# A change to a kernel

A Trainium2 kernel in Tile for eight cores. Each change is traced through the code before it is run; then its result is given, and at the end why.

## The inputs

From the reference program:

~~~python
D_MODEL = 1024
BATCH = 1
SEQ = 512
DEPTH = 2
GRID_W = 64
CTX_LEN = 256
EPS = 1e-6
N_MOD = 9
D_FF = 2816
D_CONV = 512
CONV_W = 3
MLA_HEADS = 8
MLA_NOPE = 64
MLA_ROPE = 32
MLA_V = 64
MLA_Q_RANK = 256
MLA_KV_RANK = 128
MLA_SCALE = (MLA_NOPE + MLA_ROPE) ** -0.5
ROPE_BASE = 10000.0
Q_BLOCK = 128
EVEN_Q_START = 3 * D_CONV
EVEN_KV_START = EVEN_Q_START + MLA_Q_RANK
D_EVEN_IN = EVEN_KV_START + MLA_KV_RANK + MLA_ROPE
D_EVEN_OUT = D_CONV + MLA_HEADS * MLA_V
HGRN_HEADS = 8
HGRN_EXPAND = 128
D_HGRN = HGRN_HEADS * HGRN_EXPAND
HGRN_SCALE = HGRN_EXPAND ** -0.5
HGRN_CHUNK = 64
D_ODD_IN = 5 * D_HGRN
N_EVEN = (DEPTH + 1) // 2
N_ODD = DEPTH // 2
kernel_name = "hybrid_conv_mla_hgrn2_macaron_dit"
_drawn_inputs = setup_float32
def setup_float32(seed: int = 0) -> dict:
    key = jax.random.key(0)
    ks = jax.random.split(key, 22)
    def nrm(k, shape, scale=1.0):
        return jax.random.normal(k, shape, jnp.float32) * scale
    def w(k, shape, fan_in, scale=1.0):
        return nrm(k, shape, scale * fan_in ** -0.5)
    def gain(k, shape):
        return 1.0 + nrm(k, shape, 0.02)
    return {
        "x": nrm(ks[0], (BATCH, SEQ, D_MODEL)),
        "c": nrm(ks[1], (BATCH, D_MODEL)),
        "ctx": nrm(ks[2], (BATCH, CTX_LEN, D_MODEL)),
        "c_ctx": nrm(ks[3], (D_MODEL,)),
        "ada_w": w(ks[4], (DEPTH, D_MODEL, N_MOD * D_MODEL), D_MODEL, 0.5),
        "ada_b": nrm(ks[5], (DEPTH, N_MOD * D_MODEL), 0.02),
        "norm_g": gain(ks[6], (DEPTH, 3, D_MODEL)),
        "ffn_w1": w(ks[7], (DEPTH, 2, D_MODEL, D_FF), D_MODEL),
        "ffn_w3": w(ks[8], (DEPTH, 2, D_MODEL, D_FF), D_MODEL),
        "ffn_w2": w(ks[9], (DEPTH, 2, D_FF, D_MODEL), D_FF),
        "even_w_in": w(ks[10], (N_EVEN, D_MODEL, D_EVEN_IN), D_MODEL),
        "even_conv_w": w(ks[11], (N_EVEN, CONV_W, D_CONV), CONV_W),
        "mla_q_norm_g": gain(ks[12], (N_EVEN, MLA_Q_RANK)),
        "mla_w_uq": w(ks[13], (N_EVEN, MLA_Q_RANK, MLA_HEADS * (MLA_NOPE + MLA_ROPE)), MLA_Q_RANK),
        "mla_kv_norm_g": gain(ks[14], (N_EVEN, MLA_KV_RANK)),
        "mla_w_ukv": w(ks[15], (N_EVEN, MLA_KV_RANK, MLA_HEADS * (MLA_NOPE + MLA_V)), MLA_KV_RANK),
        "even_w_out": w(ks[16], (N_EVEN, D_EVEN_OUT, D_MODEL), D_EVEN_OUT),
        "odd_w_in": w(ks[17], (N_ODD, D_MODEL, D_ODD_IN), D_MODEL),
        "hgrn_lb_logits": nrm(ks[18], (DEPTH, 2, D_HGRN), 0.1),
        "hgrn_g_norm_g": gain(ks[19], (N_ODD, HGRN_EXPAND)),
        "odd_w_out": w(ks[20], (N_ODD, D_HGRN, D_MODEL), D_HGRN),
        "final_norm_g": gain(ks[21], (D_MODEL,)),
    }
def setup_float32(seed=0):
    import zlib
    import numpy as np
    out = dict(_drawn_inputs(seed))
    spreads = {}
    factors = {'ctx': 4.694,
     'norm_g': 3.933,
     'mla_q_norm_g': 23.147,
     'mla_kv_norm_g': 24.458,
     'hgrn_lb_logits': 3.88,
     'hgrn_g_norm_g': 54.945,
     'final_norm_g': 7.603}
    for name, (base, spread) in spreads.items():
        noise = np.random.default_rng([zlib.crc32(name.encode()), seed]).standard_normal(out[name].shape)
        drawn = base * np.exp(spread * noise) if base else spread * noise
        out[name] = __import__('jax').numpy.asarray(drawn.astype(out[name].dtype))
    for name, factor in factors.items():
        out[name] = (out[name] * factor).astype(out[name].dtype)
    return out
def setup_inputs():
    return {k: jnp.asarray(v).astype(jnp.bfloat16) for k, v in setup_float32(0).items()}
~~~

## The kernel

This version passes the check below.

~~~python
import numpy as np
import ml_dtypes
import concourse.bass as bass
from concourse import mybir
dt = mybir.dt
ALU = mybir.AluOpType
AF = mybir.ActivationFunctionType
AX = mybir.AxisListType
F32, F16, BF, FR, I32 = dt.float32, dt.float16, dt.bfloat16, dt.float32r, dt.int32
GROUPS = [list(range(8))]
EPS = 1e-6
MLA_SCALE = 96 ** -0.5
HG_SCALE = 128 ** -0.5
def input_shard_spec():
    C = ("core_a", "core_b", "hbm")
    return {
        "ffn_w1": (None, None, None, C),
        "ffn_w3": (None, None, None, C),
        "ffn_w2": (None, None, C, None),
        "even_conv_w": (None, None, C),
        "mla_w_uq": (None, None, C),
        "mla_w_ukv": (None, None, C),
        "odd_w_out": (None, C, None),
        "hgrn_lb_logits": (None, None, C),
    }
def _rope():
    inv = (10000.0 ** (-np.arange(8, dtype=np.float32) / 8)).astype(np.float32)
    tok = np.arange(512)
    ang = np.stack([(tok // 64)[:, None] * inv, (tok % 64)[:, None] * inv], 1).astype(np.float32)
    c = np.repeat(np.cos(ang)[:, :, None, :], 2, 2).reshape(512, 32)
    s = np.repeat(np.sin(ang)[:, :, None, :], 2, 2).reshape(512, 32)
    q = np.zeros((64, 768), np.float32)
    q[0:32, 0:512] = c.T
    q[32:64, 0:512] = s.T
    q[0:32, 512:] = 1.0
    return q
def _masks():
    s = np.arange(128)[:, None]
    t = np.arange(128)[None]
    same = (s // 64) == (t // 64)
    return np.stack([same & (s <= t), same & (s >= t)], 1).astype(np.uint16)
def kernel(tc, ins, outs):
    nc = tc.nc
    V, A, T, SP = nc.vector, nc.scalar, nc.tensor, nc.sync
    pid = SP.partition_id()
    eye = np.eye(128, dtype=np.float32)
    qtab_d = nc.inline_tensor(_rope(), name="qtab_d")
    mask_d = nc.inline_tensor(_masks(), name="mask_d")
    idh_d = nc.inline_tensor(eye.astype(np.float16), name="idh_d")
    idb_d = nc.inline_tensor(eye.astype(ml_dtypes.bfloat16), name="idb_d")
    with tc.sbuf_pool(name="cst", bufs=1) as C, tc.sbuf_pool(name="wt", bufs=1) as W, \
            tc.sbuf_pool(name="act", bufs=1) as P, tc.sbuf_pool(name="wk", bufs=2) as K, \
            tc.psum_pool(name="pm", bufs=1) as PM:
        def ps_mm(tag="mm"):
            return PM.tile([128, 512], F32, name=tag, tag=tag, bufs=2 if tag == "mm" else 3)
        def ps_st(shape, d=F32):
            return PM.tile(shape, d, name="st", tag="st", bufs=3)
        def ps_ys():
            return PM.tile([128, 8, 32], F32, name="ys", tag="st", bufs=3)
        def mx(shape, d=F32):
            return PM.tile(shape, d, name="mx", tag="mx", bufs=3)
        last = [None]
        clk = [0.0]
        def mm(out, lhsT, rhs, start, stop):
            last[0] = T.matmul(out, lhsT=lhsT, rhs=rhs, start=start, stop=stop)
            n = 1
            for d in out.shape[1:]:
                n *= d
            clk[0] += max(n * 0.000513, 0.03) + (0.2 if lhsT.dtype == FR else 0.0)
            return last[0]
        def dep(later, earlier):
            tc.add_manual_dep(later.ins, earlier.ins.name,
                              mybir.DependencyInfo(mybir.DependencyClass.Sync, mybir.DependencyReason.DATA), reason="pace")
        def ld(out, in_):
            d = SP.dma_start(out=out, in_=in_)
            if last[0] is not None:
                dep(d, last[0])
            return d
        Q, ev, tasks = [], {}, []
        next_load = [0.0]
        def run():
            while tasks:
                if Q and clk[0] >= next_load[0]:
                    Q.pop(0)()
                    next_load[0] = clk[0] + 1.4
                best = None
                for t in tasks:
                    w = t[1]
                    at = w if isinstance(w, float) else ev.get(w)
                    if at is None:
                        continue
                    if at <= clk[0]:
                        best = t
                        break
                if best is None:
                    ats = [t[1] if isinstance(t[1], float) else ev.get(t[1]) for t in tasks]
                    ats = [a for a in ats if a is not None] + ([next_load[0]] if Q else [])
                    if not ats:
                        raise RuntimeError("nothing to emit: " + str([t[1] for t in tasks]))
                    clk[0] = max(clk[0], min(ats))
                    continue
                try:
                    w = next(best[0])
                    best[1] = clk[0] + w if isinstance(w, (int, float)) else w
                except StopIteration:
                    tasks.remove(best)
        def add(*gens):
            tasks.extend([g, 0.0] for g in gens)
        def done(name, delay=0.0):
            ev[name] = clk[0] + delay
        def gather(dst, src, pat, stream, kind="repeat"):
            with tc.collective(replica_groups=GROUPS, shared_outs=[dst], sems=1, stream=stream) as cc:
                inc = cc.remote_dma_broadcast_einops(dst, src, remote_sem=cc.sems[0], **{kind: pat})
                cc.wait_inc(cc.sems[0], inc, acquire=[dst])
        cc_ = C.tile([128, 2, 8], BF, name="cc_")
        A.dma_start(out=cc_[:, 0, :], in_=ins["c"][0, :].rearrange("(p k) -> p k", k=8))
        A.dma_start(out=cc_[:, 1, :], in_=ins["c_ctx"].rearrange("(p k) -> p k", k=8))
        idb = C.tile([128, 128], BF, name="idb")
        A.dma_start(out=idb[:], in_=idb_d[:, :])
        ada0a = W.tile([128, 8, 256], BF, name="ada0a")
        SP.dma_start(out=ada0a[:], in_=ins["ada_w"][0, :, bass.ds(pid * 256, 256)].rearrange("(p k) n -> p k n", k=8))
        xrow = P.tile([96, 1024], BF, name="xrow", tag="xrow")
        SP.dma_start(out=xrow[64:96], in_=ins["ctx"][0, bass.ds(pid * 32, 32), :])
        for g in range(2):
            SP.dma_start(out=xrow[g * 32:(g + 1) * 32], in_=ins["x"][0, bass.ds(pid * 32 + g * 256, 32), :])
        rowa = C.tile([50, 128], BF, name="rowa")
        A.dma_start(out=rowa[0:48], in_=ins["norm_g"].rearrange("l j (k p) -> (l j k) p", p=128))
        SP.dma_start(out=rowa[48:50], in_=ins["ada_b"][0, bass.ds(pid * 256, 256)].rearrange("(m p) -> m p", p=128))
        rows = C.tile([35, 128], BF, name="rows")
        V.memset(rows[:], 0.0)
        late = [
            lambda: SP.dma_start(out=rows[0:7], in_=ins["ada_b"][0, bass.ds(pid * 896 + 2048, 896)].rearrange("(m p) -> m p", p=128)),
            lambda: SP.dma_start(out=rows[7:16], in_=ins["ada_b"][1, bass.ds(pid * 1152, 1152)].rearrange("(m p) -> m p", p=128)),
            lambda: SP.dma_start(out=rows[16:24], in_=ins["final_norm_g"].rearrange("(k p) -> k p", p=128)),
            lambda: SP.dma_start(out=rows[24:26], in_=ins["mla_q_norm_g"].rearrange("o (k p) -> (o k) p", p=128)),
            lambda: SP.dma_start(out=rows[26:27], in_=ins["mla_kv_norm_g"][:, :]),
            lambda: SP.dma_start(out=rows[27:28], in_=ins["hgrn_g_norm_g"][:, :]),
            lambda: SP.dma_start(out=rows[28:32], in_=ins["hgrn_lb_logits"].rearrange("l d p -> (l d) p")),
            lambda: SP.dma_start(out=rows[32:35, 0:64], in_=ins["even_conv_w"][0])]
        idh = C.tile([128, 128], F16, name="idh")
        qtab = C.tile([128, 768], F32, name="qtab")
        mask = C.tile([128, 2, 2, 128], dt.uint16, name="mask")
        w13, w2 = {}, {}
        def ffn_pieces(l, j):
            w13[l, j] = W.tile([128, 2, 8, 352], BF, name=f"w13_{l}{j}", tag="w13", bufs=2)
            w2[l, j] = W.tile([128, 3, 1024], BF, name=f"w2_{l}{j}", tag="w2", bufs=2)
            a, b = w13[l, j], w2[l, j]
            f2 = ins["ffn_w2"][l, j]
            def w13p(w, h):
                ld(a[:, w, 4 * h:4 * h + 4], ins[("ffn_w1", "ffn_w3")[w]][l, j].rearrange("(k p) f -> p k f", p=128)[:, 4 * h:4 * h + 4])
            return [lambda w=w, h=h: w13p(w, h) for w in range(2) for h in range(2)] + [
                lambda: ld(b[:, 0:2], f2[0:256].rearrange("(k p) f -> p k f", p=128)),
                lambda: ld(b[0:96, 2], f2[256:352])]
        f00 = ffn_pieces(0, 0)
        for i in range(4):
            f00[i]()
        for f in late:
            f()
        SP.dma_start(out=idh[:], in_=idh_d[:, :])
        adab = W.tile([128, 8, 896], BF, name="ada0b", tag="ada")
        ewin = ins["even_w_in"][0]
        win0 = W.tile([128, 8, 672], BF, name="win0", tag="win")
        wc, wcv = win0[:, :, 0:416], win0[:, :, 416:672]
        wuq = W.tile([128, 2, 96], BF, name="wuq")
        wukv = W.tile([128, 128], BF, name="wukv")
        wo = [W.tile([128, 1024], BF, name=f"wo{l}") for l in range(2)]
        ada1 = {}
        wod = {}
        def ada0b_piece(i):
            ld(adab[:, 2 * i:2 * i + 2], ins["ada_w"][0].rearrange("(p k) n -> p k n", k=8)[:, 2 * i:2 * i + 2, bass.ds(pid * 896 + 2048, 896)])
        def ada1_piece(i):
            if not ada1:
                ada1[0] = W.tile([128, 8, 1152], BF, name="ada1", tag="ada")
            ld(ada1[0][:, i:i + 1], ins["ada_w"][1].rearrange("(p k) n -> p k n", k=8)[:, i:i + 1, bass.ds(pid * 1152, 1152)])
        def conv_piece(i, o):
            ld(wcv[:, :, i * 64:(i + 1) * 64], ewin[:, bass.ds(pid * 64 + o, 64)].rearrange("(k p) f -> p k f", p=128))
        def small_piece():
            ld(wuq[:], ins["mla_w_uq"][0].rearrange("(k p) f -> p k f", p=128))
            ld(wukv[:], ins["mla_w_ukv"][0])
            ld(qtab[64:128], qtab_d[:, :])
            for h in range(2):
                ld(wo[0][h * 64:(h + 1) * 64], ins["even_w_out"][0, bass.ds(pid * 64 + h * 512, 64), :])
        def wod_piece(i):
            if not wod:
                wod[0] = W.tile([128, 8, 5, 128], BF, name="wod", tag="win")
            ld(wod[0][:, :, i, :], ins["odd_w_in"][0][:, bass.ds(pid * 128 + i * 1024, 128)].rearrange("(k p) f -> p k f", p=128))
        def small2_piece():
            for j in range(2):
                ld(mask[:, :, j, :], mask_d[:, :, :])
            ld(wo[1][:], ins["odd_w_out"][0])
        ones = {}
        for n in (1024, 256, 128):
            ones[n] = C.tile([128, 128], BF, name=f"ones{n}")
            V.memset(ones[n][:], 1.0 / n)
        e_hi = float(ml_dtypes.bfloat16(8 * EPS))
        epsr = C.tile([128, 2, 256], BF, name="epsr")
        V.memset(epsr[:, 0], e_hi)
        V.memset(epsr[:, 1], 8 * EPS - e_hi)
        def add_eps(ps, n):
            for i in range(2):
                mm(ps, lhsT=ones[1024][:], rhs=epsr[:, i, 0:n], start=False, stop=i == 1)
        pre = A.preload_act_table_set("natural_log_exp_and_others")
        def sigmoid(out, x):
            first_act = A.activation(out, x, AF.Exp, scale=-1.0)
            A.activation(out, out, AF.Ln, bias=1.0)
            A.activation(out, out, AF.Exp, scale=-1.0)
            return first_act
        cs = C.tile([128, 2, 8], F32, name="cs")
        dep(sigmoid(cs[:], cc_[:]), pre)
        V.tensor_tensor(cs[:], cs[:], cc_[:], ALU.mult)
        sc = C.tile([128, 8, 4], F16, name="sc")
        V.tensor_copy(sc[:, :, 0:2], cs[:].rearrange("p v k -> p k v"))
        V.tensor_tensor(sc[:, :, 2:4], cs[:].rearrange("p v k -> p k v"), sc[:, :, 0:2], ALU.subtract)
        X = [P.tile([128, 8, 32], F32, name=f"X{g}") for g in range(3)]
        xps = mx([128, 8, 96], BF)
        for k in range(8):
            T.transpose(xps[:, k, :], xrow[:, k * 128:(k + 1) * 128], idb[0:96, 0:96])
        for g in (2, 0, 1):
            V.tensor_copy(X[g][:], xps[:, :, g * 32:(g + 1) * 32])
        vpa = ps_st([128, 50], BF)
        T.transpose(vpa[:], rowa[:], idb[0:50, 0:50])
        veca = C.tile([128, 50], F32, name="veca")
        V.tensor_copy(veca[:], vpa[:])
        vec = C.tile([128, 35], F32, name="vec")
        def late_vec():
            vps = ps_st([128, 35], BF)
            T.transpose(vps[:], rows[:], idb[0:35, 0:35])
            V.tensor_copy(vec[:], vps[:])
        ng = veca[:, 0:48].rearrange("p (l j k) -> p l j k", l=2, j=3)
        MOD = {}
        for l in range(2):
            MOD[l] = [C.tile([128, 3, 2, 8], F32, name=f"{n}{l}") for n in ("am", "bm", "gm")]
        def ada_mods(l, m0, n, wt, brow):
            ps = ps_st([128, n, 4])
            for m in range(n):
                for k in range(8):
                    mm(ps[:, m, :], lhsT=wt[:, k, m * 128:(m + 1) * 128], rhs=sc[:, k, :], start=k == 0, stop=k == 7)
            lo = C.tile([128, n, 2], F32, name=f"alo{l}{m0}")
            A.copy(lo[:], ps[:, :, 2:4])
            V.tensor_tensor(lo[:], lo[:], brow.unsqueeze(2).to_broadcast([128, n, 2]), ALU.add)
            snd = C.tile([128, n, 2], F32, name=f"asnd{l}{m0}")
            V.tensor_tensor(snd[:], ps[:, :, 0:2], lo[:], ALU.add)
            allm = C.tile([128, 8, 2 * n], F32, name=f"mods{l}{m0}")
            gather(allm[:], snd[:].rearrange("p m v -> p (m v)"), "R p f -> S p R f", "m")
            def use():
                mv = allm[:].rearrange("p r (i v) -> p (r i) v", v=2).rearrange("p (m k) v -> p m v k", k=8)
                am, bm, gm = MOD[l]
                def sel(c):
                    js = [j for j in range(3) if m0 <= 3 * j + c < m0 + n]
                    if not js:
                        return None, None
                    f = 3 * js[0] + c - m0
                    return slice(js[0], js[-1] + 1), mv[:, f:f + 3 * len(js) - 2:3]
                j, s = sel(1)
                for v in range(2):
                    V.scalar_tensor_tensor(am[:, j, v], s[:, :, v], 1.0, ng[:, l, j, :], ALU.add, ALU.mult)
                j, s = sel(0)
                for v in range(2):
                    V.tensor_copy(bm[:, j, v], s[:, :, v])
                j, s = sel(2)
                if s is not None:
                    for v in range(2):
                        V.tensor_scalar(gm[:, 0:3:2, v], s[:, 0:3:2, v], 0.5, None, ALU.mult)
                    V.tensor_copy(gm[:, 1], s[:, 1])
            return use
        def rsqrt(ms, n):
            y = K.tile([128, 96], F32, name="ry")
            A.activation(y[:, 0:n], ms, AF.Ln)
            A.activation(y[:, 0:n], y[:, 0:n], AF.Exp, scale=-0.5)
            return y
        def b_t(ap, n=32):
            return ap.unsqueeze(2).to_broadcast([128, 8, n])
        def rms_a(g, gain):
            sq = K.tile([128, 8, 32], BF, name=f"sq{g}", tag=f"sq{g}", bufs=1)
            A.activation(sq[:], X[g][:], AF.Square)
            if gain is None:
                return sq, None
            xa = K.tile([128, 8, 32], F32, name=f"xa{g}", tag=f"xa{g}", bufs=1)
            V.tensor_tensor(xa[:], X[g][:], b_t(gain), ALU.mult)
            return sq, xa
        def rms_b(*sqs):
            st = ps_st([128, 96])
            for i, sq in enumerate(sqs):
                o = st[:, i * 32:i * 32 + 32]
                for k in range(8):
                    mm(o, lhsT=ones[1024][:], rhs=sq[:, k, :], start=k == 0, stop=False)
                add_eps(o, 32)
            n = len(sqs)
            rs = rsqrt(st[:, 0:32 * n], 32 * n)
            return [rs[:, i * 32:i * 32 + 32].unsqueeze(1).to_broadcast([128, 8, 32]) for i in range(n)]
        def rms_c(xa, rb, out, bias=None):
            if bias is None:
                V.tensor_tensor(out, xa[:], rb, ALU.mult)
            else:
                V.tensor_tensor(xa[:], xa[:], rb, ALU.mult)
                V.tensor_tensor(out, xa[:], b_t(bias), ALU.add)
        UO = [P.tile([128, 8, 32], F16, name=f"UO{g}") for g in range(3)]
        UA = [P.tile([128, 8, 8, 32], F16, name=f"UA{g}") for g in range(3)]
        RCV = [P.tile([128, 8, 256], F16, name=f"RCV{g}") for g in range(3)]
        PART = [P.tile([128, 8, 8, 32], F16, name=f"PART{g}") for g in range(3)]
        def gather_u(g, l, j):
            done(("UO", g, l, j), 2.3)
            gather(UA[g][:].rearrange("p r k t -> p r (k t)"), UO[g][:].rearrange("p k t -> p (k t)"),
                   "R p f -> S p R f", f"g{g}")
            done(("U", g, l, j), 5.0)
        def scatter(g, terms, tag, name):
            n = len(terms)
            def part(pt, d, ms):
                for m in ms:
                    lh, rh = terms[m]
                    o = pt[:, d % 2 * 256:d % 2 * 256 + 256]
                    mm(o, lhsT=lh[:, d * 128:(d + 1) * 128], rhs=rh, start=m == 0, stop=m == n - 1)
            pts = {}
            if n > 1:
                for d2 in range(2):
                    pts[d2] = ps_mm(tag)
                    part(pts[d2], 2 * d2, range(n - 1))
            for d2 in range(4):
                pt = pts[d2] if d2 in pts else ps_mm(tag)
                part(pt, 2 * d2, [n - 1] if d2 in pts else range(n))
                part(pt, 2 * d2 + 1, range(n))
                o = PART[g][:, :, 2 * d2:2 * d2 + 2, :].rearrange("p s k t -> p k s t")
                i = pt[:].rearrange("p (k s t) -> p k s t", k=2, s=8)
                if d2 % 2 == 0:
                    A.copy(o, i)
                else:
                    V.tensor_copy(o, i)
                if d2 < 3:
                    yield 0.0
            gather(RCV[g][:], PART[g][:].rearrange("p s k t -> p s (k t)"), "R p S f -> S p R f", f"g{g}", "rearrange")
            done(name, 3.6)
        def fin(g, l, j):
            ys = ps_ys()
            for r in range(8):
                mm(ys[:].rearrange("p k t -> p (k t)"), lhsT=idh[:], rhs=RCV[g][:, r, :], start=r == 0, stop=r == 7)
            t = K.tile([128, 8, 32], F32, name="nt")
            V.tensor_tensor(t[:], ys[:], b_t(MOD[l][2][:, j, 1 if g == 2 else 0, :]), ALU.mult)
            V.tensor_tensor(X[g][:], X[g][:], t[:], ALU.add)
        def step(g, l, j, l2, j2):
            yield ("R", g, l, j)
            yield ("mod", l, j)
            yield ("mod", l2, j2)
            fin(g, l, j)
            v = 1 if g == 2 else 0
            am, bm, _ = MOD[l2]
            sq, xa = rms_a(g, am[:, j2, v, :])
            yield 1.5
            rms_c(xa, rms_b(sq)[0], UO[g][:], bm[:, j2, v, :])
            gather_u(g, l2, j2)
            yield 0.0
        busy = [None]
        def gemm(g, l, j, first=None):
            yield ("U", g, l, 2 * j)
            yield ("w", l, j)
            while busy[0]:
                yield 0.3
            busy[0] = (g, l, j)
            w_a, w_b = w13[l, j], w2[l, j]
            h = K.tile([128, 3, 256], F16, name="h", tag="h")
            for m in range(3):
                M = 128 if m < 2 else 96
                pt = ps_mm()
                for w in range(2):
                    for k in range(8):
                        mm(pt[0:M, w * 256:(w + 1) * 256], lhsT=w_a[:, w, k, m * 128:m * 128 + M],
                           rhs=UA[g][:, :, k, :], start=k == 0, stop=k == 7)
                        if first and m == w == k == 0:
                            first()
                    if w == 0:
                        yield 0.0
                s = K.tile([128, 256], F32, name="s", tag="s")
                sigmoid(s[0:M], pt[0:M, 0:256])
                hp = K.tile([128, 256], F32, name="hp", tag="hp")
                A.copy(hp[0:M], pt[0:M, 0:256])
                V.tensor_tensor(hp[0:M], hp[0:M], pt[0:M, 256:512], ALU.mult)
                V.tensor_tensor(h[0:M, m, :], s[0:M], hp[0:M], ALU.mult)
                yield 0.0
            for d in scatter(g, [(w_b[0:(128, 128, 96)[m], m], h[0:(128, 128, 96)[m], m, :]) for m in range(3)], "mm",
                             ("R", g, l, 0 if j == 0 else 2)):
                yield d
            busy[0] = None
            left[l, j] -= 1
            if not left[l, j]:
                after_ffn(l, j)
        wq = W.tile([128, 2, 128], FR, name="wq")
        wkv = W.tile([128, 128], FR, name="wkv")
        def mix0_weights():
            V.tensor_copy(wcv[:, :, 192:224], wc[:, :, 384:416])
            for i in range(2):
                V.tensor_scalar(wq[:, i, 0:96], wuq[:, i], vec[:, 24 + i:25 + i], None, ALU.mult)
            for a in range(2):
                o = 16 * a
                V.tensor_scalar(wcv[:, :, 224 + o:232 + o], wc[:, :, 392 + o:400 + o], -1.0, None, ALU.mult)
                V.tensor_copy(wcv[:, :, 232 + o:240 + o], wc[:, :, 384 + o:392 + o])
                V.tensor_scalar(wq[:, :, 96 + o:104 + o], wq[:, :, 72 + o:80 + o], -1.0, None, ALU.mult)
                V.tensor_copy(wq[:, :, 104 + o:112 + o], wq[:, :, 64 + o:72 + o])
            V.tensor_scalar(wkv[:], wukv[:], vec[:, 26:27], None, ALU.mult)
        CA = [P.tile([128, 8, 96], FR, name=f"CA{g}", tag=f"CA{g}") for g in range(3)]
        KT = P.tile([128, 768], FR, name="KT", tag="KT")
        QT = [P.tile([96, 256], FR, name=f"QT{g}") for g in range(3)]
        VV = P.tile([128, 6, 64], F16, name="VV")
        AB = [P.tile([128, 256], F16, name=f"AB{g}") for g in range(3)]
        gv = P.tile([64, 514 + 258], F32, name="gv", tag="gv")
        gb = P.tile([64, 768], F32, name="gb", tag="gb")
        for o in (0, 513, 514, 771):
            V.memset(gv[:, o:o + 1], 0.0)
        def latents(g):
            yield ("UO", g, 0, 1)
            yield "wc"
            cps = ps_st([128, 3, 32])
            for i in range(3):
                for k in range(8):
                    mm(cps[:, i, :], lhsT=wc[:, k, i * 128:(i + 1) * 128], rhs=UO[g][:, k, :], start=k == 0, stop=k == 7)
            csf = K.tile([128, 3, 32], F32, name="csf")
            A.activation(csf[:], cps[:], AF.Square)
            csb = K.tile([128, 3, 32], F32, name="csb")
            A.copy(csb[:], cps[:])
            csq = K.tile([128, 3, 2, 32], BF, name="csq")
            V.tensor_copy(csq[:, :, 0], csf[:])
            V.tensor_tensor(csq[:, :, 1], csf[:], csq[:, :, 0], ALU.subtract)
            yield 0.9
            cst = ps_st([128, 2, 32])
            for i in range(4):
                mm(cst[:, 0, :], lhsT=ones[256][:], rhs=csq[:, i // 2, i % 2], start=i == 0, stop=False)
            add_eps(cst[:, 0, :], 32)
            for i in range(2):
                mm(cst[:, 1, :], lhsT=ones[128][:], rhs=csq[:, 2, i], start=i == 0, stop=False)
            add_eps(cst[:, 1, :], 32)
            rs = rsqrt(cst[:].rearrange("p a b -> p (a b)"), 64)
            csend = K.tile([128, 3, 32], FR, name="csend")
            V.tensor_tensor(csend[:, 0:2], csb[:, 0:2], rs[:, 0:32].unsqueeze(1).to_broadcast([128, 2, 32]), ALU.mult)
            V.tensor_tensor(csend[:, 2], csb[:, 2], rs[:, 32:64], ALU.mult)
            gather(CA[g][:], csend[:].rearrange("p i t -> p (i t)"), "R p f -> S p R f", f"c{g}")
            done(("CA", g), 4.5)
            yield 0.0
        def conv_in(g):
            yield ("U", g, 0, 1)
            yield "wcv"
            if True:
                s_ = slice(g * 256, (g + 1) * 256)
                p2 = mx([128, 512])
                for k in range(8):
                    mm(p2[:, 0:256], lhsT=wcv[:, k, 128:256], rhs=UA[g][:, :, k, :], start=k == 0, stop=k == 7)
                for k in range(8):
                    mm(p2[:, 256:512], lhsT=wcv[:, k, 0:128], rhs=UA[g][:, :, k, :], start=k == 0, stop=k == 7)
                kr = K.tile([128, 2, 256], F32, name="rope", tag="rope")
                V.tensor_tensor(kr[64:96, 0], p2[64:96, 0:256], qtab[64:96, s_], ALU.mult)
                V.tensor_tensor(kr[64:96, 1], p2[96:128, 0:256], qtab[96:128, s_], ALU.mult)
                V.tensor_tensor(KT[64:96, s_], kr[64:96, 0], kr[64:96, 1], ALU.add)
                vs = K.tile([64, 256], F32, name="vs", tag="vs")
                A.copy(vs[:], p2[0:64, 0:256])
                A.copy(gb[:, s_], p2[64:128, 256:512])
                o = 1 + g * 256 if g < 2 else 515
                V.tensor_tensor(gv[:, o:o + 256], p2[0:64, 256:512], vs[:], ALU.mult)
                done(("gv", g), 1.0)
                yield 0.0
        def conv(g0, n):
            for g in range(g0, g0 + n // 256):
                yield ("gv", g)
            o = 514 if g0 == 2 else 0
            ct = K.tile([64, 512], F32, name="ct", tag="ct", bufs=1)
            V.tensor_scalar(ct[:, 0:n], gv[:, o:o + n], vec[0:64, 32:33], None, ALU.mult)
            for i in (1, 2):
                yield 0.7
                V.scalar_tensor_tensor(ct[:, 0:n], gv[:, o + i:o + i + n], vec[0:64, 32 + i:33 + i], ct[:, 0:n], ALU.mult, ALU.add)
            for g in range(g0, g0 + n // 256):
                c0 = (g - g0) * 256
                yield 0.5
                V.tensor_tensor(AB[g][0:64], ct[:, c0:c0 + 256], gb[:, g * 256:(g + 1) * 256], ALU.mult)
                done(("conv", g), 0.4)
        def qkv(g):
            yield ("CA", g)
            yield "wq"
            if True:
                s_ = slice(g * 256, (g + 1) * 256)
                ck = K.tile([128, 256], FR, name="ck", tag="ck")
                A.copy(ck[:].rearrange("p (r t) -> p r t", r=8), CA[g][:, :, 64:96])
                yield 0.5
                pq = mx([128, 512])
                for i in range(2):
                    mm(pq[:, 0:256], lhsT=wq[:, i, :], rhs=CA[g][:, :, i * 32:(i + 1) * 32], start=i == 0, stop=i == 1)
                mm(pq[0:64, 256:512], lhsT=wkv[:, 0:64], rhs=ck[:], start=True, stop=True)
                A.copy(KT[0:64, s_], pq[0:64, 256:512])
                A.copy(QT[g][0:64], pq[0:64, 0:256])
                q1 = K.tile([128, 2, 256], F32, name="rope", tag="rope")
                V.tensor_tensor(q1[64:96, 0], pq[64:96, 0:256], qtab[64:96, s_], ALU.mult)
                V.tensor_tensor(q1[64:96, 1], pq[96:128, 0:256], qtab[96:128, s_], ALU.mult)
                V.tensor_tensor(QT[g][64:96], q1[64:96, 0], q1[64:96, 1], ALU.add)
                vp = ps_st([128, 2, 64])
                for i in range(2):
                    mm(vp[:, i, :], lhsT=ck[:, i * 128:(i + 1) * 128], rhs=wkv[:, 64:128], start=True, stop=True)
                V.tensor_copy(VV[:, 2 * g:2 * g + 2], vp[:])
                done(("KV", g), 1.3)
                yield 0.0
        def attend(g, qi):
            for o in ((0, 1, 2) if g < 2 else (2,)):
                yield ("KV", o)
                yield ("gv", o)
            if g < 2 and 2 * g + qi >= 2:
                yield ("at", 2 * g + qi - 2)
            parts = ([(0, 512)] if g < 2 else []) + [(512, 768)]
            n = len(parts)
            m_ = K.tile([128, 8], F32, name="mxs")
            pss = []
            for i, (a, b) in enumerate(parts):
                pS = mx([128, 512])
                mm(pS[:, 0:b - a], lhsT=QT[g][:, qi * 128:(qi + 1) * 128], rhs=KT[0:96, a:b], start=True, stop=True)
                V.reduce_max(m_[:, i:i + 1], pS[:, 0:b - a], axis=AX.X)
                pss.append(pS)
            V.tensor_scalar(m_[:, 2:3], m_[:, 0:1], m_[:, n - 1:n], -MLA_SCALE, ALU.max, ALU.mult)
            pr = K.tile([128, 768], F16, name="pr", tag="pr")
            for i, (a, b) in enumerate(parts):
                A.activation(pr[:, a:b], pss[i][:, 0:b - a], AF.Exp, bias=m_[:, 2:3], scale=MLA_SCALE, accum_out=m_[:, 3 + i:4 + i])
            yield 1.5
            if n == 2:
                V.tensor_tensor(m_[:, 3:4], m_[:, 3:4], m_[:, 4:5], ALU.add)
            V.reciprocal(m_[:, 5:6], m_[:, 3:4])
            dg = K.tile([128, 128], F16, name="dg")
            V.tensor_scalar(dg[:], idh[:], m_[:, 5:6], None, ALU.mult)
            yield 0.9
            lo = parts[0][0] // 128
            pT = K.tile([128, 6, 128], F16, name="pT", tag="pT")
            for a in range(lo, 6, 3) if n == 2 else (4,):
                e = min(a + 3, 6)
                tp = ps_st([128, 3, 128])
                for i in range(a, e):
                    mm(tp[:, i - a, :], lhsT=pr[:, i * 128:(i + 1) * 128], rhs=dg[:], start=True, stop=True)
                (A.copy if a else V.tensor_copy)(pT[:, a:e], tp[:, 0:e - a])
            yield 0.7
            po = ps_st([128, 128])
            for i in range(lo, 6):
                mm(po[64:128, :], lhsT=VV[:, i, :], rhs=pT[:, i, :], start=i == lo, stop=i == 5)
            V.tensor_copy(AB[g][64:128, qi * 128:(qi + 1) * 128], po[64:128, :])
            done(("ab", g, qi), 0.4)
            if g < 2:
                done(("at", 2 * g + qi), 0.0)
            yield 0.0
        def mix0_out(g):
            yield ("conv", g)
            yield ("ab", g, 0)
            yield ("ab", g, 1)
            for d in scatter(g, [(wo[0], AB[g][:])], "mx", ("R", g, 0, 1)):
                yield d
        hg = {}
        def hg_setup():
            d = C.tile([128, 4], F32, name="ld")
            V.tensor_tensor(d[:, 0:2], vec[:, 28:30], vec[:, 30:32], ALU.subtract)
            V.tensor_tensor(d[:, 2:4], vec[:, 30:32], vec[:, 28:30], ALU.subtract)
            ol = C.tile([128, 4], F32, name="ol")
            sigmoid(ol[:], d[:])
            qc = C.tile([128, 2], F32, name="qc")
            V.tensor_scalar(qc[:], ol[:, 0:2], -HG_SCALE, None, ALU.mult)
            d0 = C.tile([128, 512], F32, name="d0")
            V.memset(d0[:], 1.0)
            V.memset(d0[:].rearrange("p (c t) -> p c t", c=8)[:, :, 0:1], 0.0)
            att = P.tile([128, 2, 2, 2, 128], F16, name="ATT")
            V.memset(att[:], 0.0)
            gs_ = P.tile([128, 2, 256], F32, name="GS", tag="KT")
            GS.extend(gs_[:, g] for g in range(2))
            kk_ = P.tile([128, 3, 2, 256], BF, name="KK", tag="CA2")
            KK.extend(kk_[:, g] for g in range(3))
            qq_ = P.tile([128, 2, 3, 256], BF, name="QQ", tag="gv")
            QQ.extend(qq_[:, g, 0:2] for g in range(2))
            QI.extend(qq_[:, g, 2] for g in range(2))
            it_ = P.tile([128, 6, 128], F16, name="IT", tag="gb")
            dsb_ = P.tile([128, 4, 128], F16, name="DSB")
            ST.extend(P.tile([128, 12, 128], F16, name=f"ST{dr}", tag=f"CA{dr}") for dr in range(2))
            kt_ = [P.tile([128, 4, 128], BF, name=f"kt{dr}") for dr in range(2)]
            for t in kt_:
                V.memset(t[:], 0.0)
            hg.update(it=it_, kt=kt_, dsb=dsb_, om=ol[:, 0:2], lb=ol[:, 2:4], qc=qc, gn=vec[:, 27:28], d0=d0, att=att)
        GS, KK, QQ, QI, ST = [], [], [], [], []
        PL = P.tile([128, 3, 2, 4], F32, name="PL")
        DS = {}
        order = [[8, 9, 10, 11] + list(range(8)), [11, 10, 9, 8] + list(range(7, -1, -1))]
        pos = [{c: n for n, c in enumerate(o)} for o in order]
        def hg_in(g):
            yield ("U", g, 1, 1)
            yield "wod"
            w = wod[0]
            def proj(pt, i):
                for k in range(8):
                    mm(pt, lhsT=w[:, k, i, :], rhs=UA[g][:, :, k, :], start=k == 0, stop=k == 7)
            def plb(dr):
                return PL[:, g, dr].unsqueeze(2).to_broadcast([128, 4, 64])
            def c4(ap):
                return ap.rearrange("p (c t) -> p c t", c=4)
            pz = mx([128, 512])
            proj(pz[:, 0:256], 2)
            proj(pz[:, 256:512], 3)
            th = K.tile([128, 512], F32, name="th", tag="rope")
            sigmoid(th[:], pz[:])
            lf = K.tile([128, 2, 256], F32, name="lf", bufs=1)
            for dr in range(2):
                A.activation(lf[:, dr], th[:, dr * 256:(dr + 1) * 256], AF.Ln, bias=hg["lb"][:, dr:dr + 1], scale=hg["om"][:, dr:dr + 1])
            pi = mx([128, 256])
            proj(pi[:], 1)
            iv = K.tile([128, 256], F16, name="iv")
            V.tensor_copy(iv[:], pi[:])
            yield 1.2
            ip = ps_st([128, 2, 128], F16)
            for hf in range(2):
                T.transpose(ip[:, hf, :], iv[:, hf * 128:(hf + 1) * 128], idh[:])
            if g < 2:
                pq = mx([128, 256])
                proj(pq[:], 0)
            b = K.tile([128, 2, 256], F32, name="b", bufs=1)
            V.tensor_tensor_scan(b[:].rearrange("p d t -> p (d t)"), hg["d0"][:], lf[:].rearrange("p d t -> p (d t)"), 0.0, ALU.mult, ALU.add)
            A.activation(PL[:, g], b[:].rearrange("p d (c t) -> p d c t", c=4)[:, :, :, 63], AF.Exp)
            A.copy(hg["it"][:, 2 * g:2 * g + 2, :], ip[:])
            V.tensor_tensor(b[:, 1], lf[:, 1], b[:, 1], ALU.subtract)
            en = K.tile([128, 512], F32, name="en", tag="ct", bufs=1)
            A.activation(en[:], b[:].rearrange("p d t -> p (d t)"), AF.Exp, scale=-1.0)
            if g < 2:
                ep = K.tile([128, 512], F32, name="ep", bufs=1)
                A.activation(ep[:], b[:].rearrange("p d t -> p (d t)"), AF.Exp)
            V.scalar_tensor_tensor(KK[g].rearrange("p d t -> p (d t)"), th[:], 1.0, en[:], ALU.subtract, ALU.mult)
            kend = K.tile([128, 256], BF, name="kend")
            V.tensor_tensor(c4(kend[:]), c4(KK[g][:, 0]), plb(0), ALU.mult)
            if g < 2:
                pg = mx([128, 256])
                proj(pg[:], 4)
                tg = K.tile([128, 256], F32, name="tg", tag="ck")
                sigmoid(tg[:], pg[:])
                V.tensor_tensor(GS[g], tg[:], pg[:], ALU.mult)
            yield 1.8
            for dr in (1, 0):
                ke = kend[:] if dr == 0 else KK[g][:, 1]
                kp = ps_st([128, 2, 128], BF)
                for hf in range(2):
                    T.transpose(kp[:, hf, :], ke[:, hf * 128:(hf + 1) * 128], idb[:])
                kt = hg["kt"][dr]
                A.copy(kt[0:64, 0:4:2], kp[0:64])
                (V.tensor_copy if dr else A.copy)(kt[64:128, 1:4:2], kp[64:128])
            if g < 2:
                for dr in range(2):
                    V.scalar_tensor_tensor(QQ[g][:, dr], pq[:], hg["qc"][:, dr:dr + 1], ep[:, dr * 256:(dr + 1) * 256], ALU.mult, ALU.mult)
                V.tensor_tensor(c4(QI[g]), c4(QQ[g][:, 1]), plb(1), ALU.mult)
            yield 0.8
            for dr in (1, 0):
                kt = hg["kt"][dr]
                dsp = mx([128, 4, 128])
                for c in range(4):
                    mm(dsp[:, c, :], lhsT=kt[:, c, :], rhs=hg["it"][:, 2 * g + c // 2, :], start=True, stop=True)
                if g == 0 and dr == 1:
                    A.copy(hg["dsb"][:], dsp[:])
                    dsp = hg["dsb"]
                for c in range(4):
                    DS[dr, 4 * g + c] = dsp[:, c, :]
            if g < 2:
                pa = mx([128, 2, 2, 128])
                for dr in range(2):
                    for hf in range(2):
                        s_ = slice(hf * 128, hf * 128 + 128)
                        mm(pa[:, dr, hf, :], lhsT=KK[g][:, dr, s_], rhs=QQ[g][:, dr, s_], start=True, stop=True)
            if g == 2:
                for n in range(4):
                    for dr in range(2):
                        states(dr, [n])
            elif g == 0:
                states(0, range(4, 8))
            else:
                for n in range(4):
                    states(1, [4 + n])
                    if n < 3:
                        states(0, [8 + n])
            if g < 2:
                V.copy_predicated(hg["att"][:, g], mask[:], pa[:])
            if g == 1:
                states(1, range(8, 11))
            done(("hg", g), 0.0 if g != 1 else 2.8)
            yield 0.0
        def states(dr, ns):
            for n in ns:
                c = order[dr][n]
                if n == 0:
                    V.tensor_copy(ST[dr][:, 0, :], DS[dr, c])
                else:
                    V.scalar_tensor_tensor(ST[dr][:, n, :], ST[dr][:, n - 1, :], PL[:, c // 4, dr, c % 4:c % 4 + 1], DS[dr, c], ALU.mult, ALU.add)
        YS = [P.tile([128, 256], F16, name=f"YS{g}") for g in range(2)]
        def hg_out(g):
            for o in range(3):
                yield ("hg", o)
            if g == 0:
                yield "hgo1"
            po = mx([128, 256])
            for hf in range(2):
                o = po[:, hf * 128:(hf + 1) * 128]
                for dr in range(2):
                    mm(o, lhsT=hg["it"][:, 2 * g + hf, :], rhs=hg["att"][:, g, dr, hf, :], start=dr == 0, stop=False)
                for cc2 in range(2):
                    c = 4 * g + 2 * hf + cc2
                    t0 = (2 * hf + cc2) * 64
                    for dr in range(2):
                        mm(po[:, t0:t0 + 64], lhsT=ST[dr][:, pos[dr][c] - 1, :],
                           rhs=(QQ[g][:, 0], QI[g])[dr][:, t0:t0 + 64], start=False, stop=cc2 == 1 and dr == 1)
            osq = K.tile([128, 256], BF, name="osq", tag="pr")
            A.activation(osq[:], po[:], AF.Square)
            t = K.tile([128, 256], F32, name="yt", tag="vs")
            V.scalar_tensor_tensor(t[:], po[:], hg["gn"], GS[g], ALU.mult, ALU.mult)
            if g == 1:
                done("hgo1")
            yield 0.4
            st = ps_st([128, 256])
            mm(st[:], lhsT=ones[128][:], rhs=osq[:], start=True, stop=False)
            add_eps(st[:], 256)
            l_ = K.tile([128, 256], F32, name="lg", tag="pT")
            A.activation(l_[:], st[:], AF.Ln)
            A.activation(l_[:], l_[:], AF.Exp, scale=-0.5)
            V.tensor_tensor(YS[g][:], t[:], l_[:], ALU.mult)
            yield 1.2
            for d in scatter(g, [(wo[1], YS[g][:])], "mx", ("R", g, 1, 1)):
                yield d
        def final(g):
            yield ("R", g, 1, 2)
            fin(g, 1, 2)
            sq, xa = rms_a(g, vec[:, 16:24])
            yield 1.5
            fo = K.tile([128, 8, 32], BF, name="fo")
            rms_c(xa, rms_b(sq)[0], fo[:])
            yield 2.2
            fp = mx([32, 1024], BF)
            for k in range(8):
                T.transpose(fp[:, k * 128:(k + 1) * 128], fo[:, k], idb[:])
            p_ = slice(g * 32, g * 32 + 32)
            A.copy(hg["fs"][p_, 0:512], fp[:, 0:512])
            V.tensor_copy(hg["fs"][p_, 512:1024], fp[:, 512:1024])
            FA = hg["FA"]
            gather(FA[p_], hg["fs"][p_], "R p f -> S p R f", f"g{g}")
            SP.dma_start(out=outs[0][0, g * 256:(g + 1) * 256, :].rearrange("(r t) d -> t r d", r=8), in_=FA[p_])
            yield 0.0
        c, a_, b_ = 2, 0, 1
        left = {(0, 0): 3, (0, 1): 3, (1, 0): 3, (1, 1): 2}
        def mark(name, delay=3.5):
            return lambda: done(name, delay)
        def after_ffn(l, j):
            if (l, j) == (0, 0):
                Q.extend(ffn_pieces(1, 0) + [mark(("w", 1, 0))])
            elif (l, j) == (0, 1):
                Q.extend(ffn_pieces(1, 1) + [mark(("w", 1, 1))])
            elif (l, j) == (1, 0):
                hg["FA"] = W.tile([64, 8, 1024], BF, name="FA", tag="ada")
                hg["fs"] = P.tile([64, 1024], BF, name="fs", tag="xrow")
        def first():
            f00[4]()
            f00[5]()
            for i in range(4):
                ada0b_piece(i)
            done("first")
        def ada0b():
            yield "first"
            yield 6.5
            late_vec()
            use = ada_mods(0, 2, 7, adab, vec[:, 0:7])
            yield 4.0
            use()
            for j in range(1, 3):
                done(("mod", 0, j), 0.0)
            ev["mod", 0, 0] = ev["mod", 0, 1]
            for h in range(2):
                Q.append(lambda h=h: ld(wc[:, 4 * h:4 * h + 4], ewin[:, 1536:1952].rearrange("(k p) f -> p k f", p=128)[:, 4 * h:4 * h + 4]))
            Q.append(mark("wc"))
            for i, o in enumerate((512, 0, 1024)):
                Q.append(lambda i=i, o=o: conv_piece(i, o))
            Q.extend([small_piece, mark("wcv0")] + ffn_pieces(0, 1) + [mark(("w", 0, 1))])
            Q.extend([lambda i=i: ada1_piece(i) for i in range(8)] + [mark("ada1")])
            yield 0.0
        def weights0():
            yield "wcv0"
            mix0_weights()
            done("wcv", 0.8)
            done("wq", 0.8)
            yield 0.0
        def ada1_mods():
            yield "ada1"
            use = ada_mods(1, 0, 9, ada1[0], vec[:, 7:16])
            yield 4.0
            use()
            for j in range(3):
                done(("mod", 1, j), 0.0)
            yield 0.0
        def late_loads():
            for g in range(3):
                yield ("R", g, 0, 1)
            hg_setup()
            Q.extend([lambda i=i: wod_piece(i) for i in (2, 3, 1, 4, 0)] + [small2_piece, mark("wod")])
            yield 0.0
        with tc.manual_schedule(engines={mybir.EngineType.PE, mybir.EngineType.DVE, mybir.EngineType.Activation}):
            use_mods = ada_mods(0, 0, 2, ada0a, veca[:, 48:50])
            rbs = rms_b(*[rms_a(g, None)[0] for g in (c, a_, b_)])
            use_mods()
            for g, rb in zip((c, a_, b_), rbs):
                xa = K.tile([128, 8, 32], F32, name=f"xa{g}", tag=f"xa{g}", bufs=1)
                v = 1 if g == 2 else 0
                V.tensor_tensor(xa[:], X[g][:], b_t(MOD[0][0][:, 0, v, :]), ALU.mult)
                rms_c(xa, rb, UO[g][:], MOD[0][1][:, 0, v, :])
                gather_u(g, 0, 0)
            clk[0] = 6.0
            done(("w", 0, 0))
            next_load[0] = 0.0
            add(ada0b(), weights0())
            add(*[step(g, 0, 0, 0, 1) for g in (a_, b_, c)])
            add(*[latents(g) for g in (a_, b_, c)])
            add(*[qkv(g) for g in (a_, b_, c)])
            add(*[conv_in(g) for g in (a_, b_, c)])
            add(*[attend(g, q) for g in (a_, b_, c) for q in range(2)])
            add(conv(2, 256), conv(0, 512))
            add(*[mix0_out(g) for g in (a_, b_, c)])
            add(*[step(g, 0, 1, 0, 2) for g in (a_, b_, c)])
            add(*[step(g, 0, 2, 1, 0) for g in (a_, b_, c)])
            add(*[step(g, 1, 0, 1, 1) for g in (a_, b_, c)])
            add(hg_in(b_), hg_out(b_), hg_out(a_))
            add(*[step(g, 1, 1, 1, 2) for g in (b_, a_)])
            add(*[final(g) for g in (b_, a_)])
            add(hg_in(a_), hg_in(c), late_loads(), ada1_mods())
            add(gemm(c, 0, 0, first=first), gemm(a_, 0, 0), gemm(b_, 0, 0))
            add(*[gemm(g, 0, 1) for g in (a_, b_, c)])
            add(*[gemm(g, 1, 0) for g in (a_, b_, c)])
            add(*[gemm(g, 1, 1) for g in (b_, a_)])
            run()
~~~

## The check

Each version is built for the chip and then run in the instruction-level simulator with its race detector on. The run must end, and the outputs must be finite and agree with the reference within bounds. A version can fail by a data race, a semaphore race, a deadlock, NaN or inf, wrong values, a read of memory that it has not written, or a refusal by the build. The simulator fills memory that was never written with NaN and refuses most reads of bytes that still belong to an earlier tile. Tile gives a tile its slot at its first write; tiles of one tag take their slots in the order in which the code first writes them, while other ready work may be reordered; a deadlock over slots is found when the kernel is built.

## Change 1, to the kernel above

~~~diff
--- before.py
+++ after.py
@@ -52,11 +52,11 @@
             tc.sbuf_pool(name="act", bufs=1) as P, tc.sbuf_pool(name="wk", bufs=2) as K, \
             tc.psum_pool(name="pm", bufs=1) as PM:
         def ps_mm(tag="mm"):
-            return PM.tile([128, 512], F32, name=tag, tag=tag, bufs=2 if tag == "mm" else 3)
+            return PM.tile([128, 512], F32, name=tag, tag=tag, bufs=3)
         def ps_st(shape, d=F32):
-            return PM.tile(shape, d, name="st", tag="st", bufs=3)
+            return PM.tile(shape, d, name="st", tag="st", bufs=2)
         def ps_ys():
-            return PM.tile([128, 8, 32], F32, name="ys", tag="st", bufs=3)
+            return PM.tile([128, 8, 32], F32, name="ys", tag="st", bufs=2)
         def mx(shape, d=F32):
             return PM.tile(shape, d, name="mx", tag="mx", bufs=3)
         last = [None]
@@ -348,13 +348,13 @@
             rms_c(xa, rms_b(sq)[0], UO[g][:], bm[:, j2, v, :])
             gather_u(g, l2, j2)
             yield 0.0
-        busy = [None]
+        busy = [0]
         def gemm(g, l, j, first=None):
             yield ("U", g, l, 2 * j)
             yield ("w", l, j)
-            while busy[0]:
+            while busy[0] == 2:
                 yield 0.3
-            busy[0] = (g, l, j)
+            busy[0] += 1
             w_a, w_b = w13[l, j], w2[l, j]
             h = K.tile([128, 3, 256], F16, name="h", tag="h")
             for m in range(3):
@@ -367,18 +367,16 @@
                         if first and m == w == k == 0:
                             first()
                     if w == 0:
+                        s = K.tile([128, 256], F32, name="s", tag="s")
+                        sigmoid(s[0:M], pt[0:M, 0:256])
+                        V.tensor_tensor(s[0:M], s[0:M], pt[0:M, 0:256], ALU.mult)
                         yield 0.0
-                s = K.tile([128, 256], F32, name="s", tag="s")
-                sigmoid(s[0:M], pt[0:M, 0:256])
-                hp = K.tile([128, 256], F32, name="hp", tag="hp")
-                A.copy(hp[0:M], pt[0:M, 0:256])
-                V.tensor_tensor(hp[0:M], hp[0:M], pt[0:M, 256:512], ALU.mult)
-                V.tensor_tensor(h[0:M, m, :], s[0:M], hp[0:M], ALU.mult)
-                yield 0.0
+                V.tensor_tensor(h[0:M, m, :], s[0:M], pt[0:M, 256:512], ALU.mult)
+                yield 0.0 if m < 2 else 1.0
             for d in scatter(g, [(w_b[0:(128, 128, 96)[m], m], h[0:(128, 128, 96)[m], m, :]) for m in range(3)], "mm",
                              ("R", g, l, 0 if j == 0 else 2)):
                 yield d
-            busy[0] = None
+            busy[0] -= 1
             left[l, j] -= 1
             if not left[l, j]:
                 after_ffn(l, j)
~~~

### Trace

1. The diff, hunk by hunk.
 - `ps_mm`: tag "mm" goes from 2 to 3 PSUM slots; "mx" stays at 3.
 - `ps_st`, `ps_ys`: tag "st" goes from 3 to 2.
 - `busy` becomes a counter that admits two `gemm` generators.
 - `gemm` body: sigmoid and `s*x` move between the w=0 and w=1 matmuls, tag "hp" goes, and the third m yields 1.0.
 - The exit decrements `busy`.

2. PSUM space. The tags hold mm 3 + st 2 + mx 3 = 8 tiles, each padded to one bank. The Trainium skill's PSUM page gives 8 banks per partition, so the total fits exactly, as 2+3+3 did.

3. Can "st" deadlock with 2 slots? A tile that lives across a `yield` would be the danger.
 - `latents` reads `cps` by `A.activation`, `A.copy` before `yield 0.9`, and `cst` is consumed at once.
 - `attend` copies each `tp` before the next one; `po` is copied at once.
 - In `hg_in`, `ip` is copied into `hg["it"]` before `yield 1.8`, and the `kp` tiles go one by one.
 - `fin`, `rms_b`, `ada_mods`, `late_vec` and `hg_out` all consume theirs in the same segment.
 At most one is live in code order, so two slots suffice.

4. Can "mm" deadlock with 3 slots? A gemm in its m loop holds one `pt`. In `scatter`, `pts[0]` and `pts[1]` are both written in the first segment; after its yield only `pts[1]` is live. The worst case is one gemm holding 1 while the other allocates 2, which makes 3. Slots come from a free pool, so this closes.

5. Tags "s" and "h" in pool K, with 2 slots each. One `s` is live per gemm, written after w=0 and read last by `V.tensor_tensor(h[0:M, m, :], s[0:M], pt[0:M, 256:512], ...)`. One `h` is live per gemm until the scatter's last matmul, and `busy[0] -= 1` comes after that. A third gemm enters only afterwards. SBUF shrinks by the removed "hp".

6. PSUM bank conflict inside `pt`: ACT and DVE read columns 0:256 while PE goes on to columns 256:512 of the same bank. Tile serializes any same-bank pair of two engines within a tensor, so the w=1 matmuls wait for both readers. The w=1 `start` clears bits only, not data, and the w=0 group is complete. Each new DVE operation has one PSUM input and one SBUF input, all at partition 0, which is legal. (s·x)·y replaces s·(x·y), a rounding difference only.

7. Which orders depended on `busy`? `states` carries a recurrence: `ST[dr][:, n - 1, :]` feeds n. With `order[0] = [8,9,10,11,0..7]`, group c (g=2) must write n=0..3, group a (g=0) then does `states(0, range(4, 8))`, and group b (g=1) does n=8..10. The question is whether any `yield` in `hg_in` enforces c before a. `hg_in` waits for `("U", g, 1, 1)` and "wod" only. No event names another group's states. The order therefore comes only from the order in which `gemm(g, 1, 0)` finishes.

8. The scheduler: `run` takes the first task in list order with `at <= clk[0]`. `gemm(g,0,1)` and `gemm(g,1,0)` are each added in the order a, b, c, so c has the lowest priority within its phase. Under the old lock, a gemm that had started kept the others out, so a c that entered first also finished first. Under the new count, a second gemm may enter, and since most yields are 0.0, whichever stands earlier in the list takes every segment.

9. Costs by `clk`. One 256-column matmul is 0.131. A gemm is 48 of these (6.3) plus 24 in the scatter (3.15), about 9.5. From the end of a gemm to the next U: 3.6 + fin 1.05 + 1.5 + stats 0.3 + 5.0, about 11.5.

10. Phase (0,0): its list is c, a, b, and all three U fall near 6.4. c runs to about 12.7 and yields 1.0, a enters, and c's scatter finishes near 18.6 because c stands first. a ends near 29, b near 39. The order c, a, b survives here. c's mixing needs only its own `KV` and `gv`, so c reaches `gemm(c,0,1)` near 55, before a (about 73), whose attention needs group b's keys.

11. Phases (0,1) and (1,0). Let a's (0,1) gemm end at tA.
 - b's (0,1) gemm has its U by about then and precedes every (1,0) gemm in the list, so it takes the PE until about tA + 9.5.
 - c's (1,0) gemm, even if already admitted, gets only the 1.0 windows.
 - U of a for (1,0) comes near tA + 11.5. c thus has about 2 plus one or two windows, short of 9.5.
 - `gemm(a,1,0)` then enters as the second holder and stands before c, so it takes the next 6.3 without a break. In its 1.0 window c gets a segment or so, then a's scatter runs through.
 a ends first, near tA + 21 to 23. b's U arrives around then, and b also stands before c.

12. Could c already be finished? That requires c's (0,1) gemm to end some 20 before tA or earlier. It begins near 55, competes with attention work that stands earlier in the list, and tA is near 83 to 86; if a enters before c's scatter, c is delayed further. c's U for (1,0) is near 82 at the earliest, so it is not finished. These figures are estimates, yet the margin is several units. "wod" is queued once the mixing ends, and its lateness would not help c: `hg_in(b_)` and `hg_in(a_)` precede `hg_in(c)` in the list.

13. Consequence: `hg_in(a_)` reaches its last segment before `hg_in(c)`. Its `states(0, range(4, 8))` issues `V.scalar_tensor_tensor(ST[0][:, 4, :], ST[0][:, 3, :], PL..., DS[0, 0], ...)`. `DS[0, 0]` exists, since group a made it, so tracing raises no KeyError. But `ST[0][:, 3, :]` is written only by group c's `states(dr, [3])`, later in DVE order. `ST0` takes the slot of tag "CA0", so its bytes there are unwritten for this tile and still belong to `CA[0]`.

14. Remaining places. `w13` slots for (1,0) are loaded only after `left[0, 0]` reaches 0, so both holders have finished reading. `FA` exists before `final`, since `hg_out` waits for all three groups. The gathers into `UA`, `RCV` and `CA` use per-group streams and destinations.

15. Weighing: the bank budget, slots and same-bank accesses all close. What remains is the unguarded recurrence order in `states`, which the exclusive lock had preserved by timing. The forecast is a read of state that group c has not yet written. The doubt lies in the hand-estimated clock.

Verdict before the run: it reads memory that it has not written, or goes out of bounds (chance of passing: 27 in 100).

### Result

The version read memory that it had not written, or went out of bounds.

~~~text
concourse.bass_interp.WorkerFailure: Worker process crashed during simulation: 1 (exit code 1), 2 (exit code 1), 3 (exit code 1), 4 (exit code 1), 5 (exit code 1), 6 (exit code 1), 7 (exit code 1), 8 (exit code 1)
Worker 1 raised RuntimeError: Attempt to read data for sbuf tensor ST0_1719 (id: 193) accessed memory that's potentially conflicting with
- CA0_209 (line 396, id: 54)
(The other workers' errors are in this exception's `raised`, and on stderr.)
~~~

## Trying a fix

Steps 7 and 13 found it: `ST0_1719` is the new tile in tag "CA0", and the bytes that `states` reads there still belong to `CA0_209` (id 54). Order c, a, b must be imposed. Waiting at the head of `hg_in` also protects the shared `kt` tiles and the "mx" slots.

~~~diff
--- before.py
+++ after.py
@@ -576,4 +576,6 @@
             yield ("U", g, 1, 1)
             yield "wod"
+            if g != 2:
+                yield ("hg", 2 if g == 0 else 0)
             w = wod[0]
             def proj(pt, i):
~~~

Group a now starts only after `done(("hg", 2))`, and group b only after `done(("hg", 0))`, so every `ST` slice is written before it is read. No cycle arises, since `gemm(c, 1, 0)` needs nothing from `hg_in`. At most one `hg_in` holds `pq` across a yield, so its last segment needs only three "mx" slots. The remaining risk is a race or slot fault later in the program, which the crash hid; it weighs little. Chance of passing: 86 in 100.

The patched version passed the check.

The run confirms that the order c, a, b removes the read; the patched version was not run on a chip. It cures the fault with more order than `states` needs: a group's projections no longer overlap an earlier group's `hg_in`. The two-holder `gemm` stays whole. The head wait also keeps groups apart on `kt` and on `lf` (`bufs=1`), which passes from the first segment to the second; neither was tested alone.

## Why change 1 failed

Entry n of `states` (n > 0) needs entry n - 1, so the group that writes entry n - 1 must come first, which an event or the fixed order of the code can ensure. Before the change nothing in `hg_in` named another group; the exclusive `busy` lock kept a started `gemm` of group 2 ahead of group 0 by timing alone.

A run on a chip would be harmed: stale `CA0` bytes would enter the recurrence as state, giving wrong values (not run).

The trace in hindsight. The trace reached the real cause; steps 7 and 13 decided it. Step 4's "after its yield only `pts[1]` is live" holds, since the first `yield 0.0` follows the copy of `pts[0]`. The recount of step 9 gives 48 × 0.131 = 6.3 and 24 × 0.131 = 3.15, as written. Steps 10 to 12 rest on hand-estimated clock values; the failing run settles that an entry of `ST0` was read before it was written, not those times. The message names no entry: entry 3 is read too early when group 0 comes before group 2, as step 13 has it. The last sentence of step 7 is too narrow: "wod" can hold back groups whose `U` has come, and the place of each `hg_in` in the task list then counts too. The pass of the patched version bears out the missing order and says nothing of the times either.

To carry over. When a change lets formerly exclusive generators interleave, list each later recurrence across groups, such as `states`, and check that an event or the fixed order of the code, not finishing order, puts the writer of entry n - 1 first.
